# A change to a kernel

A Trainium2 kernel in raw Bass. Each change is traced through the code before it is run; then its result is given, and at the end why.

## The inputs

From the reference program:

~~~python
D_MODEL = 1024
BATCH = 1
SEQ = 256
DEPTH = 1
GRID_W = 64
CTX_LEN = 256
N_HEADS = 8
N_KV_HEADS = 2
HEAD_DIM = 128
ROPE_THETA = 10000.0
Q_BLOCK = 128
CONV_DIM = 512
CONV_WIDTH = 31
FFN_DIM = 2816
FFN_CONV_WIDTH = 3
EPS = 1e-6
Q_DIM = N_HEADS * HEAD_DIM
KV_DIM = N_KV_HEADS * HEAD_DIM
IN_DIM = Q_DIM + 2 * KV_DIM + 2 * CONV_DIM + 2 * D_MODEL
SPLITS = (Q_DIM, Q_DIM + KV_DIM, Q_DIM + 2 * KV_DIM, Q_DIM + 2 * KV_DIM + 2 * CONV_DIM)
CHUNK = 64
HEAD_DIM_2 = 64
H_SB = 8
H_CH = 8
W_SB = H_SB * HEAD_DIM_2
W_CH = H_CH * HEAD_DIM_2
MIX_WIDTH = W_SB + W_CH
LOOKBACK = 8
BAND = (LOOKBACK + 1) * CHUNK
REL_CLIP = 128
D_FF = 2816
PLE_DIM = 256
NEG_INF = -1e30
_drawn_inputs = setup_inputs
def setup_inputs(seed=0):
    out = dict(first_inputs(seed))
    for name, value in second_inputs(seed + 1).items():
        if name != "x":
            out[name + "_2"] = value
    return out
def setup_inputs(seed=0):
    import zlib
    import numpy as np
    out = dict(_drawn_inputs(seed))
    spreads = {}
    factors = {'ctx': 3.254,
     'norm1_g': 8.0,
     'q_norm_g': 8.0,
     'k_norm_g': 8.0,
     'conv_dw_b': 6.132,
     'conv_ln_g': 23.648,
     'conv_ln_b': 23.872,
     'norm2_g': 6.739,
     'ffn_dw_b': 8.0,
     'rel_bias_2': 7.431,
     'g_ffn2_pre_2': 2.803,
     'g_ffn2_post_2': 4.09,
     'g_ple_post_2': 3.073}
    for name, (base, spread) in spreads.items():
        noise = np.random.default_rng([zlib.crc32(name.encode()), seed]).standard_normal(out[name].shape)
        drawn = base * np.exp(spread * noise) if base else spread * noise
        out[name] = __import__('jax').numpy.asarray(drawn.astype(out[name].dtype))
    for name, factor in factors.items():
        out[name] = (out[name] * factor).astype(out[name].dtype)
    return out
~~~

## The kernel

This version passes the check below. Parts that the changes do not touch are left out, as marked.

~~~python
from contextlib import ExitStack
import numpy as np
import concourse.bass as bass
from concourse import mybir
P = 128
D = 1024
KD = D // P
T = 256
TT = T // P
HD = 128
NH = 8
NKV = 2
# ... lines 13 to 17 left out
KF = F // P
NPAIR = KF // 2
# ... lines 20 to 23 left out
CH = 2048
NR = 4
# ... lines 26 to 36 left out
_n = 0
for _name, _rows in VROWS:
# ... lines 39 to 49 left out
for _h in range(NH):
# ... lines 51 to 55 left out
    for _ in range(MOD_PER_HEAD[_h]):
# ... lines 57 to 63 left out
    if _h == 6:
        STAGES.append(("ln_bc", 0, 1))
STAGES += [("pv7", 0, 1), ("convout1", 1, 2)]
ROTATE3 = {f"g{_h}" for _h in range(NH)} | {f"pv{_h}" for _h in range(NH)}
ROTATE3 |= {"ln_mean", "ln_var", "ln_bc", "convout0", "convout1"}
STAGES += [("attnout0", 1, 1), ("attnout1", 1, 1), ("g1b", 0, 2), ("attnout2", 1, 1), ("attnout3", 1, 1)]
# ... lines 70 to 76 stand in the diff
STREAM = [_c for _c in STREAM if _c[0] not in _ahead and not _c[0].startswith("mod")]
_heads = [(_name, 0) for _name in _ahead[:2]]
for _h in range(NH):
    _heads += [(f"{_block}.{_k}", 0) for _head, _block, _k in MOD_AT if _head == _h] + [(_ahead[2 + _h], 0)]
STREAM[_at:_at] = _heads
for _name, _chunks in (("scale2", (("attnout1", 0), ("wout", 0), ("wout", 3), ("up0", 0))),
                       ("gate2", tuple(("down0", _j) for _j in range(4, 8)))):
    for _j, _chunk in enumerate(_chunks):
        STREAM.insert(STREAM.index(_chunk), (_name, _j))
POS = {_chunk: _c for _c, _chunk in enumerate(STREAM)}
TP = 4
# ... lines 88 to 95 stand in the diff
_s = _free = 0
for _name, _nc, _na in STAGES:
    SPLIT[_name], ACC[_name] = _s, len(BANK)
    if _name.startswith("mod"):
        BANK += [MOD_BANK] * _na
        continue
    _s += _nc - WHOLE.get(_name, 0)
# ... lines 103 to 112 stand in the diff
        BANK += [TP + 3, 0, 1, 2]
        _free = 3
        continue
# ... lines 116 to 126 left out
    _banks = 3 if _name in ROTATE3 else NR
    for _ in range(_na):
        BANK.append(_free)
        _free = (_free + 1) % _banks
# ... lines 131 to 137 stand in the diff
def before_in_bank(i):
    last = [next((n for n in range(i - 1, -1, -1) if b in banks_of(n)), None) for b in banks_of(i)]
    return sorted({n for n in last if n is not None})
TOKEN_STAGES = ("kv", "wout", "down0", "down1", "va", "vb", "wout2", "down2", "gate")
USED = []
_u = 0
for _name, _nc, _na in STAGES:
    if _name.startswith("mod"):
        continue
    if _name == "q":
        USED += [("q_used", 2), ("q_used", 3), ("acc_ready", ACC["q"] + 4)]
        continue
# ... lines 150 to 159 stand in the diff
                _u += 1
                USED.append(("chunk_used", _u))
        else:
            USED.append(("acc_ready", ACC[_name] + _na // _nc * (_j + 1)))
FREED = {}
def _freed(stage, sem, first):
    n = {st[0]: st[2] for st in STAGES}[stage]
    for j in range(n):
        FREED[ACC[stage] + j] = (sem, first + j)
for _name in MOD_BLOCKS[1:]:
    FREED[MOD_ACC[_name]] = ("mod_out", MOD_N[_name])
_freed("q", "q_norm", 1)
_freed("kv", "q_norm", 5)
for _j in range(4):
# ... lines 174 to 182 left out
for _j in range(4):
    _freed(f"attnout{_j}", "at_sum", _j + 1)
_freed("g1b", "g1b_done", 1)
_freed("wout", "res_y", 1)
# ... lines 187 to 193 stand in the diff
    _freed(_name, "qk2", 2 * _n + 1)
_freed("kb1", "qk2", 8)
_freed("va", "v2", 1)
_freed("vb", "v2", 3)
for _n in range(2):
# ... lines 199 to 208 stand in the diff
    return (w, 0, 8, c0, 256)
def deep(w, r, c0):
    return (w, r, 4, c0, 512)
# ... lines 212 to 227 left out
for _j in range(2):
    SOURCE[f"convout{_j}"] = [deep("w_conv_out", 0, 512 * _j)]
for _j in range(NH):
    SOURCE[f"g{_j}"] = [square("w_in", G0 + 256 * _j)]
for _b, _name in enumerate(MOD_BLOCKS[1:]):
    for _k in range(KD):
        SOURCE[f"{_name}.{_k}"] = [("w_mod", _k, 1, (_b + 1) * MB * MW, MB * MW)]
for _b, _name in enumerate(DOTS):
    SOURCE[_name] = [("w_mod", 0, KD, (4 + _b) * D + 2 * P * _j, 2 * P) for _j in range(4)]
for _j in range(4):
    SOURCE[f"attnout{_j}"] = [square("w_attn_out", 256 * _j)]
for _n, (_gate, _up) in enumerate(((("w_up", 0), ("w_up", F)), (("w_ffn1_gate_2", 0), ("w_ffn1_up_2", 0)),
                                   (("w_ffn2_gate_2", 0), ("w_ffn2_up_2", 0)))):
    SOURCE[f"up{_n}"] = [square(w, c0 + 256 * _j) for _j in range(NPAIR) for w, c0 in (_gate, _up)]
for _n, _name in enumerate(("w_down", "w_ffn1_down_2", "w_ffn2_down_2")):
# ... lines 243 to 247 left out
glu_sig conv_in conv_dve ln_c ln_sq ln_ve ln_r ln_diag ln_n ln_y ln_hi ln_lo
sc_ready nm_ready p_exp p_rec p_scaled pt_ps pt_done a_hi a_lo g_raw g_sig at_hi at_sum yb_done ya_done mg_full mg_hi mg_lo
diag g1b_done gate_out gate_in res_y res_x ss_half fin_half2 cv_act cv_dve glu_act g_sum up_sum h_full h_hi h_lo
# ... lines 251 to 257 stand in the diff
        def sb(name, shape, dt=F32, where=ctx):
            return where.enter_context(nc.sbuf_tensor(name, shape, dt))
        raw = [sb(f"raw{i}", [P, CH]) for i in range(NR)]
        whi = [sb(f"whi{i}", [P, CH], F32R) for i in range(NR)]
        wlo = [sb(f"wlo{i}", [P, CH], F32R) for i in range(NR)]
        X = sb("X", [P, TT, D])
        phx = ExitStack()
        XN = sb("XN", [P, TT, D], F32, phx)
        FULL = sb("FULL", [P, KD, T], F32, phx)
# ... lines 267 to 274 left out
        xs = sb("x_parts", [P, KD, 2 * T], F32R)
        xhi, xlo = xs[:, :, 0:T], xs[:, :, T:2 * T]
# ... lines 277 to 310 left out
        bc = sb("bc", [P, 3, D])
# ... lines 312 to 314 left out
        phi = sb("p_hi", [P, 2, T], F32R, ph2)
        plo = sb("p_lo", [P, 2, T], F32R, ph2)
        ph2.close()
        ph3 = ExitStack()
        qk2t = [sb(f"qk2_{n}", [P, H2 // 2, T], F32, ph3) for n in ("qa", "ka", "qb", "kb")]
# ... lines 320 to 323 left out
        acc = ctx.enter_context(nc.psum_tensor("acc", [P, 2 * NR, 512], F32))
        tp = acc[:, TP:TP + 4, :]
# ... lines 326 to 335 left out
        def vec(name, n, off=0):
            at = VAT[name] + off
            return vt[:, 0, at:at + n]
        def accb(i):
            return acc[:, BANK[i], :]
        def half(buf, t):
            flat = buf[:, :, :].rearrange("p a b -> p (a b)")
            return flat[:, t * 512:(t + 1) * 512]
# ... lines 344 to 348 left out
        for name, j in STREAM:
            block, _, k = name.partition(".")
# ... lines 351 to 366 left out
        def _(sp):
            def slot_free(c):
                if c >= NR:
                    sem, value = kind[c - NR]
# ... lines 371 to 380 left out
            sp.dma_start(vt[:, :, :], a["vecs"]).then_inc(s["vec_in"], 16)
# ... lines 382 to 394 left out
            sp.dma_start(consts[:, C_FIRST:C_END], a["consts"][:, C_FIRST:C_END]).then_inc(s["rest_in"], 16)
            ring(POS["u", 1])
            sp.dma_start(CTX, a["ctx"].rearrange("(t p) d -> p t d", p=P)).then_inc(s["ctx_in"], 16)
            for name, j in STREAM[POS["u", 2]:]:
# ... lines 399 to 404 left out
                def chunk_load(m, q):
                    sp.dma_start(raw[(c0 + q) % NR][:, :].rearrange("p (a n) -> p a n", a=1),
                                 stream[bass.ds(c0 + 4 * m + q, 1), :, :].rearrange("a p n -> p a n"))\
                        .then_inc(landed[(c0 + q) % NR], 16)
                for q in range(6):
                    slot_free(c0 + q)
# ... lines 411 to 417 stand in the diff
                sp.wait_ge(s["out_x"], j + 1)
                sp.dma_start(a["out"][t * P:(t + 1) * P, b * 512:(b + 1) * 512], X[:, t, b * 512:(b + 1) * 512])\
                    .then_inc(s["out_done"], 16)
            sp.wait_ge(s["out_done"], 16 * 2 * TT)
        @block.gpsimd
        def _(pool):
            n_chain = [0]
            def chain(ins):
                n_chain[0] += 1
                ins.then_inc(s["pool_chain"], 1)
                pool.wait_ge(s["pool_chain"], n_chain[0])
# ... lines 429 to 433 left out
            def power(out, sem):
                pool.tensor_tensor(out, out, minus_half.broadcast_to([P, out.shape[1]]), ALU.pow).then_inc(sem, 1)
            def rsqrt(out, in_, width, sem):
                chain(pool.tensor_scalar(out, in_, 1.0 / width, EPS, ALU.mult, ALU.add))
                power(out, sem)
# ... lines 439 to 465 left out
            def norm(n, tiles=(0, 1)):
# ... lines 467 to 503 left out
            def post(m, n=None):
                for t in range(TT):
                    pool.wait_ge(s["f_ss"], 2 * TT * m + 2 * t + 2)
                    chain(pool.tensor_scalar(fri[:, t:t + 1], fss2[:, 2 * t:2 * t + 1], fss2[:, 2 * t + 1:2 * t + 2],
                                             EPS, ALU.add, ALU.add))
                    power(fri[:, t:t + 1], s["f_ri"])
                    if n is not None:
                        norm(n, (t,))
# ... lines 512 to 540 left out
        def _(pe):
            def chunk_ready(n):
                pe.wait_ge(s["lo_done"], n + 1)
            def bank_free(i):
                for was in before_in_bank(i):
                    sem, value = FREED[was]
                    pe.wait_ge(s[sem], value)
            def product(out, xh, xl, wh, wl, x_stationary, start, stop):
                if x_stationary:
                    pe.matmul(out, xh, wh, start=start, stop=False)
                    pe.matmul(out, xh, wl, start=False, stop=False)
                    return pe.matmul(out, xl, wh, start=False, stop=stop)
                pe.matmul(out, wh, xh, start=start, stop=False)
                pe.matmul(out, wh, xl, start=False, stop=False)
                return pe.matmul(out, wl, xh, start=False, stop=stop)
# ... lines 556 to 639 left out
            def transpose_tokens(n, source, ready="xn_ready", first=None, tiles=range(KD), banks=range(TP, TP + 4)):
# ... lines 641 to 647 left out
            def x_ready(n, b):
                if n in EDGES:
                    pe.wait_ge(s["bx_lo"], 4 * EDGES[n] + b + 1)
                else:
                    pe.wait_ge(s["xlo"], 4 * ((1, 5).index(n)) + b + 1)
            def edge_transposes(n, t):
                pe.wait_ge(s["xn_ready"], TT * n + t + 1)
                for k in EDGE_ORDER:
                    mm = pe.transpose(acc[:, X_BANKS[n] + k // 2, (k % 2) * T + t * P:(k % 2) * T + (t + 1) * P],
                                      XN[:, t, k * P:(k + 1) * P], ident)
                    if k % 2:
                        mm.then_inc(s["bt_act" if k < KD // 2 else "bt_dve"], 1)
# ... lines 660 to 674 left out
            def whole_pair(name, n):
                whole_products(name, n, 0, 0, 0)
                whole_products(name, n, 0, 0, 1)
                whole_products(name, n, 1, 0, 0)
                edge_transposes(n, 1)
                whole_products(name, n, 1, 0, 1)
                for j in range(2):
                    for o in range(2):
                        whole_products(name, n, j, 1, o)
# ... lines 684 to 867 left out
            for j in range(4):
                si, i = SPLIT[f"attnout{j}"], ACC[f"attnout{j}"]
# ... lines 870 to 879 left out
                mm.then_inc(s["acc_ready"], 1)
                if j == 1:
                    pe.wait_ge(s["diag"], 1)
                    for b in range(2):
                        bank_free(ACC["g1b"] + b)
                        pe.matmul(accb(ACC["g1b"] + b), negone, half(XN, 2 + b), start=True, stop=True)\
                            .then_inc(s["acc_ready"], 1)
            def first_tile_of_up():
                pe.wait_ge(s["g1b_done"], 2)
                edge_transposes(2, 0)
# ... lines 890 to 902 stand in the diff
                            x_ready(norm, k // 2)
# ... lines 904 to 925 stand in the diff
            def ffn_down(n):
                token_stage(SPLIT[f"down{n}"], ACC[f"down{n}"], 11, 2, 2, [(hhi, hlo, 0), (hhi, hlo, 1)], KF,
# ... lines 928 to 934 stand in the diff
                edge_transposes(3 + n, 0)
            def before_chunk(n, c):
                pe.wait_ge(s["h_lo"], NPAIR * n + c + 1)
# ... lines 938 to 1072 left out
            mixed(0, 1, [(0, 1), (1, 1)]).then_inc(s["chunk_used"], 1)
            pe.wait_ge(s["b_z"], 2 * H2)
            transpose_tokens(5, MX, tiles=range(KD // 2, KD), banks=MIX_BANKS)
            mixed(1, 1, [(0, 1), (1, 1)]).then_inc(s["chunk_used"], 1)
# ... lines 1077 to 1080 left out
                      [(k, b) for b in range(2) for k in range(2)])
            for b in range(2):
                for c in (2, 3):
# ... lines 1084 to 1102 stand in the diff
                if c == 0:
                    bank_free(i)
                w = [r[si % NR][:, :].rearrange("p (k n) -> p k n", k=2) for r in (whi, wlo)]
# ... lines 1106 to 1110 left out
                if c == 3:
                    mm.then_inc(s["acc_ready"], 1)
            for c in range(4):
# ... lines 1114 to 1116 left out
                pe.wait_ge(s["xlo"], 4 * 2 + c + 1)
                for b in range(2):
                    gate_products(0, b, c)
            for b in range(2):
                for c in range(4):
                    if b == 0:
                        pe.wait_ge(s["xlo"], 4 * 3 + c + 1)
                    gate_products(1, b, c)
        @block.scalar
        def _(act):
            n_split = [0]
            def split(si_slot, raw_slot, landed_at, used):
                act.wait_ge(landed[raw_slot], landed_at)
                if used is not None:
                    act.wait_ge(s[used[0]], used[1])
                act.copy(whi[si_slot][:, :], raw[raw_slot][:, :]).then_inc(s["hi_done"], 1)
            chunk_of = [c for c, (what, _) in enumerate(kind) if what == "lo_done"]
            def splits_to(n):
                while n_split[0] < min(n, N_SPLIT):
                    si = n_split[0]
                    c = chunk_of[si]
                    split(si % NR, c % NR, 16 * (c // NR + 1), USED[si - NR] if si >= NR else None)
                    n_split[0] += 1
            def bank_ready(i):
                act.wait_ge(s["acc_ready"], i + 1)
            def x_hi(n, gain, shift, dst, banks=range(4)):
                for b in banks:
# ... lines 1144 to 1147 left out
                    else:
                        for k in (2 * b, 2 * b + 1):
                            ins = act.activation(dst[:, k, :], ps[:, (k % 2) * T:(k % 2 + 1) * T], ACT.Identity,
                                                 scale=gain[:, k:k + 1], bias=0.0 if shift is None else shift(k))
                    ins.then_inc(s["xhi"], 1)
            def edge_x(n, t, gain, shift=None):
                for k in range(KD // 2):
                    if k % 2 == 0:
                        act.wait_ge(s["bt_act"], 4 * EDGES[n] + 2 * t + k // 2 + 1)
                    at = (k % 2) * T + t * P
                    act.activation(FULL[:, k, t * P:(t + 1) * P], acc[:, X_BANKS[n] + k // 2, at:at + P],
                                   ACT.Identity, scale=gain[:, k:k + 1],
                                   bias=0.0 if shift is None else shift(k)).then_inc(s["xf_act"], 1)
            def edge_hi(n):
                for b in range(4):
                    act.wait_ge(s["xf_act" if b < 2 else "xf_dve"], 8 * EDGES[n] + 4 + 2 * (b % 2) + 2)
                    act.copy(xhi[:, 2 * b:2 * b + 2, :], FULL[:, 2 * b:2 * b + 2, :]).then_inc(s["bx_hi"], 1)
# ... lines 1165 to 1174 left out
            def first_x(k):
                act.wait_ge(s["affine1"], k + 1)
                act.activation(FULL[:, k, :], FULL[:, k, :], ACT.Identity, scale=gainA[:, 0, k:k + 1],
                               bias=modv[:, k, 0:1]).then_inc(s["x0"], 1)
# ... lines 1179 to 1190 left out
            act.activation(FULL[:, 0, :], acc[:, 0, 0:T], ACT.Identity, scale=gainA[:, 0, 0:1],
                           bias=modv[:, 0, 0:1]).then_inc(s["x0"], 1)
# ... lines 1193 to 1280 left out
            for h in range(NH):
# ... lines 1282 to 1307 left out
                if h == 6:
                    act.wait_ge(s["ln_n"], 1)
                    for k in range(KC):
                        ins = act.activation(QT[:, k, :], conv[:, k, :], ACT.Silu, scale=vec("conv_ln_g", 1, k),
                                             bias=vec("conv_ln_b", 1, k))
                    ins.then_inc(s["ln_y"], 1)
                    act.wait_ge(s["ln_y"], 1)
                    act.copy(cvt_hi[:, :, :], QT[:, 0:4, :]).then_inc(s["ln_hi"], 1)
# ... lines 1316 to 1318 left out
            act.activation(XN[:, 0, :], bc[:, 1, :], ACT.Sigmoid).then_inc(s["c_sig"], 1)
# ... lines 1320 to 1323 left out
            for j in range(4):
                i = ACC[f"attnout{j}"]
                bank_ready(i)
                act.copy(FULL[:, 2 * j:2 * j + 2, :], acc[:, BANK[i]:BANK[i] + 2, 0:T]).then_inc(s["at_hi"], 1)
                splits_to(SPLIT["attnout0"] + 4 + j)
                act.wait_ge(s["mg_full"], j + 1)
                act.copy(xhi[:, 2 * j:2 * j + 2, :], FULL[:, 2 * j:2 * j + 2, :]).then_inc(s["mg_hi"], 1)
                if j == 1:
                    act.wait_ge(s["ln_lo"], 1)
                    for b in range(2):
                        bank_ready(ACC["g1b"] + b)
                        act.copy(bc[:, 0, b * 512:(b + 1) * 512], accb(ACC["g1b"] + b)).then_inc(s["g1b_done"], 1)
            splits_to(SPLIT["wout"] + 4)
            edge_x(2, 0, gainA[:, 2, :], lambda k: mod2[:, 8 + k:9 + k])
            splits_to(SPLIT["up0"] + 2)
            edge_x(2, 1, gainA[:, 2, :], lambda k: mod2[:, 8 + k:9 + k])
# ... lines 1340 to 1347 stand in the diff
                          ("acc_ready", i + 2 + o + 1 + 4 * m))
                def pair(j, q, first, gate):
                    if n == 0:
                        for o in range(2):
                            w = 2 * j + o
                            act.activation(half(XN, q)[:, o * T:(o + 1) * T], gate[:, o * T:(o + 1) * T],
                                           ACT.Identity, scale=vt[:, 2, bass.ds(KF + w, 1)],
                                           bias=vt[:, 2, bass.ds(3 * KF + w, 1)]).then_inc(s["cv_act"], 1)
# ... lines 1356 to 1358 left out
                        act.activation(half(XN, 2 + q), half(XN, q), ACT.Gelu_apprx_tanh).then_inc(s["glu_act"], 1)
                    else:
                        act.activation(half(XN, 2 + q), gate, ACT.Silu).then_inc(s["glu_act"], 1)
                        if not first:
                            yield
                    if not first:
                        yield
# ... lines 1366 to 1379 stand in the diff
                n_split[0] = si + 24
            ffn_up(0)
            splits_to(SPLIT["up1"])
            def final_square(t, b):
                act.wait_ge(s["res_x"], 4 + 2 * t + b + 1)
                act.activation(xs[:, 2 * t + b, :], X[:, t, b * 512:(b + 1) * 512], ACT.Square,
                               scale=float(D) ** -0.5, accum_out=fin4[:, 2 * t + b:2 * t + b + 1])\
# ... lines 1387 to 1399 left out
            def post(m, name, tiles=(0, 1), parts=None):
                for j in range(2 * tiles[0], 2 * tiles[-1] + 2) if parts is None else parts:
                    i = ACC[name] + j
                    bank_ready(i)
                    act.activation(half(XN, j), accb(i), ACT.Square, scale=float(D) ** -0.5,
                                   accum_out=fss2[:, j:j + 1]).then_inc(s["f_ss"], 1)
# ... lines 1406 to 1472 left out
            def band_exp(h):
# ... lines 1474 to 1476 left out
                for t, (lo, hi) in enumerate(((0, P), (P, SC))):
                    ins = act.activation(bpt[:, h % 2, lo:hi], bz[:, h % 2, lo:hi], ACT.Exp, scale=-1.0,
                                         bias=bmax[:, 2 * h + t:2 * h + t + 1],
# ... lines 1480 to 1485 left out
            for pair in range(H2 // 2):
                for h in (2 * pair, 2 * pair + 1):
                    act.wait_ge(s["b_tps"], h + 1)
                    if h >= 2:
                        act.wait_ge(s["acc_ready"], ACC[f"band{pair - 1}"] + 1)
                    act.copy(bt[:, h % 2, :], tp[:, 2 + h % 2, 0:SC]).then_inc(s["b_t"], 1)
                if pair + 1 < H2 // 2:
                    band_exp(2 * pair + 2)
# ... lines 1494 to 1514 stand in the diff
            splits_to(SPLIT["gate"] + 4)
            gate_hi(1)
            for t in range(TT):
                for j in (2 * t, 2 * t + 1):
                    i = ACC["gate"] + j
                    bank_ready(i)
                    act.activation(half(XN, j), accb(i), ACT.Sigmoid).then_inc(s["gate_s"], 1)
                    act.wait_ge(s["e_y"], j + 1)
                    act.activation(MX[:, t, (j % 2) * 512:(j % 2 + 1) * 512], half(XN, j), ACT.Square,
                                   scale=float(D) ** -0.5, accum_out=fss2[:, j:j + 1]).then_inc(s["f_ss"], 1)
        @block.vector
        def _(dve):
            n_split, n_chain, n_shift = [0], [0], [0]
            def chain(ins):
                n_chain[0] += 1
                ins.then_inc(s["dve_chain"], 1)
                dve.wait_ge(s["dve_chain"], n_chain[0])
            chunk_of = [c for c, (what, _) in enumerate(kind) if what == "lo_done"]
            def split(slot, raw_slot, n):
                dve.wait_ge(s["hi_done"], n)
                dve.tensor_tensor(wlo[slot][:, :], raw[raw_slot][:, :], whi[slot][:, :], ALU.subtract)\
                    .then_inc(s["lo_done"], 1)
            def splits_to(n):
                while n_split[0] < min(n, N_SPLIT):
                    si = n_split[0]
                    split(si % NR, chunk_of[si] % NR, si + 1)
                    n_split[0] += 1
            def split_half(h):
                si = n_split[0]
# ... lines 1544 to 1551 left out
            def bank_ready(i):
                dve.wait_ge(s["acc_ready"], i + 1)
# ... lines 1554 to 1583 left out
            def edge_x(n, t, gain, shift=None):
                for k in range(KD // 2, KD):
                    if k % 2 == 0:
                        dve.wait_ge(s["bt_dve"], 4 * EDGES[n] + 2 * t + k // 2 - 1)
                    at = (k % 2) * T + t * P
                    to, at = FULL[:, k, t * P:(t + 1) * P], acc[:, X_BANKS[n] + k // 2, at:at + P]
                    if shift is None:
                        ins = dve.tensor_scalar(to, at, gain[:, k:k + 1], None, ALU.mult)
                    else:
                        ins = dve.tensor_scalar(to, at, gain[:, k:k + 1], shift(k), ALU.mult, ALU.add)
                    ins.then_inc(s["xf_dve"], 1)
            def edge_lo(n):
                for b in range(4):
                    dve.wait_ge(s["bx_hi"], 4 * EDGES[n] + b + 1)
                    dve.tensor_tensor(xlo[:, 2 * b:2 * b + 2, :], FULL[:, 2 * b:2 * b + 2, :],
                                      xhi[:, 2 * b:2 * b + 2, :], ALU.subtract).then_inc(s["bx_lo"], 1)
# ... lines 1600 to 1603 left out
            def mod_out(block):
# ... lines 1605 to 1607 left out
                bias = vec("b_mod", 16, 16 * n)
# ... lines 1609 to 1624 left out
            def first_out(k):
                dve.wait_ge(s["mod_ps"], k + 1)
                by_part = modv[:, :, :].rearrange("p (q k) c -> p q k c", q=2)
                bias = vec("b_mod", 16).rearrange("p (q k c) -> p q k c", q=2, c=1)
# ... lines 1629 to 1842 left out
            def residual(name, t, b, gate, first):
# ... lines 1844 to 1846 left out
                dve.tensor_tensor(XN[:, t, at], accb(i), bc[:, gate, at], ALU.mult).then_inc(s["res_y"], 1)
                dve.wait_ge(s["res_y"], n)
                dve.tensor_tensor(X[:, t, at], X[:, t, at], XN[:, t, at], ALU.add).then_inc(s["res_x"], 1)
                dve.wait_ge(s["res_x"], n)
            def half_square(t, b, junk, v, eps, part, sem, out, done):
                if b:
                    dve.wait_ge(s[sem], t + 1)
                    dve.tensor_tensor_reduce(junk, v, v, 1.0 / D, part[:, t:t + 1], ALU.mult, ALU.add,
                                             out[:, t:t + 1]).then_inc(s[done], 1)
                else:
                    dve.tensor_tensor_reduce(junk, v, v, 1.0 / D, eps, ALU.mult, ALU.add,
                                             part[:, t:t + 1]).then_inc(s[sem], 1)
            dve.wait_ge(s["g1b_done"], 2)
            for t in range(TT):
# ... lines 1861 to 1864 left out
                if t == 0:
# ... lines 1866 to 1868 left out
                    chain(dve.scalar_tensor_tensor(gainA[:, 2, :], mod2[:, 16:24], 1.0, vec("norm2_g", 8), ALU.add,
                                                   ALU.mult))
                scale_tokens(2, t, X)
                edge_x(2, t, gainA[:, 2, :], lambda k: mod2[:, 8 + k:9 + k])
# ... lines 1873 to 1879 stand in the diff
                def taps(j, q, gate):
                    for tap, (dst, sr) in enumerate((((1, T), (0, T - 1)), ((0, T - 1), (1, T)))):
                        for o in range(2):
# ... lines 1883 to 1891 left out
                def low_part(j, q):
                    dve.wait_ge(s["h_hi"], pairs + j + 1)
                    dve.tensor_tensor(hlo[:, bass.ds(2 * j, 2), :], half(FULL, q).rearrange("p (o n) -> p o n", o=2),
                                      hhi[:, bass.ds(2 * j, 2), :], ALU.subtract).then_inc(s["h_lo"], 1)
                def add_halves(a, m, dst, sem):
                    dve.wait_ge(s["acc_ready"], a + 4 * m + 1)
                    parts = acc[:, BANK[a]:BANK[a] + 2, :].rearrange("p o (a n) -> p o n a", a=2)
                    dve.tensor_reduce(dst.rearrange("p (o n) -> p o n", o=2), parts, AX, ALU.add)\
# ... lines 1900 to 1911 stand in the diff
                        g, u = i + 2 + 2 * q, i + 3 + 2 * q
                        add_halves(g, m, half(FULL, 2 + q), "g_sum")
                        ahead(m, 2 * q)
                        if n == 0:
# ... lines 1916 to 1922 stand in the diff
                        low_part(j, q)
                n_split[0] = si + 24
            ffn_up(0)
            dve.wait_ge(s["h_full"], NPAIR)
# ... lines 1927 to 1933 left out
            def final_gain(t, b):
                at = slice(b * 512, (b + 1) * 512)
                dve.tensor_tensor(XN[:, t, at], X[:, t, at], bc[:, 2, at], ALU.mult).then_inc(s["fin_g"], 1)
# ... lines 1937 to 1963 left out
            def post(m, name, t, gain, factor, meanwhile=None):
                dve.wait_ge(s["fgain"], 16 * (m + 2))
                for b in range(2):
                    i = ACC[name] + 2 * t + b
                    dve.wait_ge(s["f_ss"], 2 * TT * m + 2 * t + b + 1)
                    dve.scalar_tensor_tensor(XN[:, t, b * 512:(b + 1) * 512], accb(i), factor,
                                             bc[:, gain, b * 512:(b + 1) * 512], ALU.mult, ALU.mult)\
                        .then_inc(s["f_y"], 1)
                if meanwhile is not None:
                    meanwhile()
                dve.wait_ge(s["f_ri"], TT * m + t + 1)
                dve.wait_ge(s["f_y"], 4 * m + 2 * t + 2)
                dve.scalar_tensor_tensor(X[:, t, :], XN[:, t, :], fri[:, t:t + 1], X[:, t, :], ALU.mult, ALU.add)\
                    .then_inc(s["f_x"], 1)
# ... lines 1978 to 2048 left out
            def group_scale(i, sem):
                dve.wait_ge(s["mx_ri"], i + 1)
                for t in range(TT):
                    at = MX[:, t, i * W2:(i + 1) * W2]
                    dve.tensor_scalar(at, at, mri[:, 2 * i + t:2 * i + t + 1], None, ALU.mult).then_inc(s[sem], 1)
# ... lines 2054 to 2076 left out
                dve.tensor_tensor_reduce(junk[:, 0:T], at, at, 1.0 / W2, mssh[:, t:t + 1], ALU.mult, ALU.add,
                                         mss[:, TT + t:TT + t + 1]).then_inc(s["mx_ss"], 1)
                dve.wait_ge(s["mx_ss"], TT + t + 1)
# ... lines 2080 to 2105 stand in the diff
            post(2, "down2", 1, 2, 0.5)
            splits_to(SPLIT["gate"] + 4)
            gate_lo(1)
            dve.wait_ge(s["f_x"], 6)
            dve.wait_ge(s["fgain"], 16 * 5)
# ... lines 2111 to 2117 stand in the diff
                    continue
                dve.wait_ge(s["f_ri"], TT * 3 + t + 1)
                for b in range(2):
                    at = slice(b * 512, (b + 1) * 512)
                    dve.wait_ge(s["out_y"], 2 * t + b + 1)
                    dve.scalar_tensor_tensor(X[:, t, at], half(FULL, 2 * t + b), fri[:, t:t + 1], X[:, t, at],
                                             ALU.mult, ALU.add).then_inc(s["out_x"], 1)
# ... lines 2125 to 2136 left out
        at = ang[t * P:(t + 1) * P]
# ... lines 2138 to 2196 left out
~~~

## The check

Each version is built for the chip and then run in the instruction-level simulator with its race detector on. The run must end, and the outputs must be finite and agree with the reference within bounds. A version can fail by a data race, a semaphore race, a deadlock, NaN or inf, wrong values, a read of memory that it has not written, or a refusal by the build. The simulator fills memory that was never written with NaN and refuses most reads of bytes that still belong to an earlier tile.

## Change 1, to the kernel above

~~~diff
--- before.py
+++ after.py
@@ -70,7 +70,7 @@
 STAGES += [("wout", 4, 4), ("up0", 22, 22), ("down0", 11, 4), ("up1", 22, 22), ("down1", 11, 4)]
 STAGES += [("qa", 2, 2), ("ka", 2, 2), ("va", 2, 2), ("vb", 2, 2), ("stick0", 0, 1), ("qb", 2, 2), ("kb0", 1, 1),
            ("stick1", 0, 1), ("kb1", 1, 1), ("band0", 0, 1), ("band1", 0, 1), ("band2", 0, 1), ("band3", 0, 1),
-           ("wout2", 4, 4), ("up2", 22, 22), ("proj", 1, 0), ("down2", 11, 4), ("gate", 4, 4)]
+           ("wout2", 4, 4), ("proj", 1, 4), ("up2", 22, 22), ("down2", 11, 4), ("gate", 4, 4)]
 STREAM = [(_name, _j) for _name, _nc, _ in STAGES for _j in range(_nc)]
 _ahead = ["g1", "g2"] + [f"g{_h}" for _h in range(3, NH)] + ["convout0", "convout1", "attnout0"]
 _at = STREAM.index(("g0", 0)) + 1
@@ -88,8 +88,9 @@
 UP_BANKS = {"up0": (0, TP), "up1": (TP, 0), "up2": (0, TP)}
 X_BANKS = {2: TP, 3: 0, 4: TP, 6: TP}
 MIX_BANKS = (2, 3, TP, TP + 1)
-WHOLE = {"q": 1, "up0": 2, "up1": 2, "up2": 2, "qa": 2}
-UP_FIRST = {"up0": 2, "up1": TP, "up2": 2}
+WHOLE = {"q": 1, "up0": 2, "up1": 2, "qa": 2}
+UP_FIRST = {"up0": (2, 3), "up1": (TP, TP + 1), "up2": (2, 0)}
+SUMS = {0: 0, 1: NPAIR - 1, 2: 2 * (NPAIR - 1) + 1}
 EDGES = {2: 0, 3: 1, 4: 2, 6: 3}
 EDGE_ORDER = (0, 1, 4, 5, 2, 3, 6, 7)
 SPLIT, ACC, BANK = {}, {}, []
@@ -103,10 +104,10 @@
     if _name == "g0" or _name == "attnout0" or _name.startswith("down"):
         _free = 0
     if _name in UP_BANKS:
-        BANK += [UP_FIRST[_name], UP_FIRST[_name] + 1]
+        BANK += UP_FIRST[_name]
         BANK += [UP_BANKS[_name][_j // 2 % 2] + 2 * (_j % 2) for _j in range(2, _na)]
         continue
-    if _name == "down0":
+    if _name in ("down0", "down2", "gate"):
         BANK += [TP + _j for _j in range(_na)]
         continue
     if _name == "u":
@@ -131,7 +132,7 @@
 N_SPLIT = _s
 MOD_N = {"modB": KD + 1}
 MOD_ACC = {"modB": ACC[f"modB.{KD - 1}"]}
-UP_ACC = {ACC[_name] + _j for _name in UP_BANKS for _j in range(2, 22)}
+UP_ACC = {ACC[_name] + _j for _name in UP_BANKS for _j in range(WHOLE.get(_name, 0), 22)}
 UP_ACC |= {ACC[f"attnout{_j}"] for _j in range(4)}
 def banks_of(i):
     return (BANK[i], BANK[i] + 1) if i in UP_ACC else (BANK[i],)
@@ -150,10 +151,7 @@
     _runs = 1
     for _j in range(WHOLE.get(_name, 0), _nc):
         _per = _nc // _runs
-        if _name == "proj":
-            _u += 1
-            USED.append(("chunk_used", _u))
-        elif _name in TOKEN_STAGES:
+        if _name in TOKEN_STAGES:
             if _j % _per == _per - 1:
                 USED.append(("acc_ready", ACC[_name] + _na // _runs * (_j // _per + 1)))
             else:
@@ -187,7 +185,8 @@
 _freed("down0", "res_y", 5)
 for _n in range(3):
     for _j in range(22):
-        FREED[ACC[f"up{_n}"] + _j] = ("up_sum", (NPAIR - 1) * _n + _j // 2) if _j > 1 else ("h_full", NPAIR * _n + 1)
+        FREED[ACC[f"up{_n}"] + _j] = ("h_full", NPAIR * _n + 1) if _j < WHOLE.get(f"up{_n}", 0) else \
+            ("up_sum", SUMS[_n] + _j // 2)
 for _n, _name in enumerate(("down1", "wout2", "down2")):
     _freed(_name, "f_y", 4 * _n + 1)
 for _n, _name in enumerate(("qa", "ka", "qb", "kb0")):
@@ -199,10 +198,11 @@
     _freed(f"stick{_n}", "stick_o", _n + 1)
 for _n in range(H2 // 2):
     _freed(f"band{_n}", "band_o", _n + 1)
+_freed("proj", "pw_done", 1)
 _freed("gate", "gate_s", 1)
 for _name in ("wout", "down0", "down1", "wout2", "down2", "gate"):
     assert BANK[ACC[_name]] % 2 == 0, _name
-for _first, _next in (("wout", "up0"), ("down0", "up1"), ("down1", "qa"), ("wout2", "up2")):
+for _first, _next in (("wout", "up0"), ("down0", "up1"), ("down1", "qa"), ("wout2", "proj")):
     assert BANK[ACC[_first]] == BANK[ACC[_next]], _next
 U0, G0 = NH * HD + 2 * NKV * HD, NH * HD + 2 * NKV * HD + 2 * CD
 def square(w, c0):
@@ -251,7 +251,7 @@
 fin_sq fin_ss fin_ss2 fin_ri fin_g fin_x f_ss f_ri f_y f_x fgain
 qk2 v2 z_ps z_abs z_exp z_ln sp_raw sp_ready sp_hi sp_lo tri_r arg_ready a_raw a_ready stick_o
 b_ps b_z b_exp b_tps b_t band_o mx_ss mx_half mx_ri mx_scaled
-p_ps pt_hi pt_lo pw_done gate_s e_y out_y out_x dve_chain pool_chain out_done""".split()
+p_ps pt_hi pt_lo pw_done pw_moved x6_act gate_s e_y out_y out_x dve_chain pool_chain out_done""".split()
 def build(nc, a):
     ctx = ExitStack()
     with ctx:
@@ -411,7 +411,7 @@
                     chunk_load(0, q)
                 with sp.Fori(0, 4) as m:
                     for q in range(4):
-                        sp.wait_ge(s["lo_done"], SPLIT[name] + 4 * m + q + 1)
+                        sp.wait_ge(s["lo_done"], SPLIT[name] + 2 - WHOLE.get(name, 0) + 4 * m + q + 1)
                         chunk_load(m, 6 + q)
             for j in range(2 * TT):
                 t, b = j // 2, j % 2
@@ -890,13 +890,31 @@
             token_stage(SPLIT["wout"], ACC["wout"], 4, 2, 2, x_tiles, KD,
                         lambda c: pe.wait_ge(s["mg_lo"], c + 1), tail=4, hook=first_tile_of_up)
             def ffn_up(n):
-                si, i = SPLIT[f"up{n}"], ACC[f"up{n}"] + 2
+                si, i = SPLIT[f"up{n}"] + 2 - WHOLE.get(f"up{n}", 0), ACC[f"up{n}"] + 2
+                def high_products(j, norm=None):
+                    pe.wait_ge(s["hi_done"], si - 2 + j + 1)
+                    bank_free(i - 2 + j)
+                    w = whi[(si - 2 + j) % NR][:, :].rearrange("p (k n) -> p k n", k=KD)
+                    for k in range(KD):
+                        if norm is not None and k % 2 == 0:
+                            x_ready(norm, k // 2)
+                        for o in range(2):
+                            pe.matmul(acc[:, BANK[i - 2 + j] + o, :], w[:, k, o * P:(o + 1) * P], xs[:, k, :],
+                                      start=(k == 0), stop=False)
+                def low_products(j):
+                    chunk_ready(si - 2 + j)
+                    w = wlo[(si - 2 + j) % NR][:, :].rearrange("p (k n) -> p k n", k=KD)
+                    for k in range(KD):
+                        for o in range(2):
+                            mm = pe.matmul(acc[:, BANK[i - 2 + j] + o, T:2 * T], w[:, k, o * P:(o + 1) * P],
+                                           xhi[:, k, :], start=False, stop=(k == KD - 1))
+                    mm.then_inc(s["acc_ready"], 1)
                 def chunk(m, q, norm=None):
-                    pe.wait_ge(s["hi_done"], si + 4 * m + q + 1)
+                    pe.wait_ge(s["lo_done"], si + 4 * m + q + 1)
                     if isinstance(m, int):
                         bank_free(i + q)
                     else:
-                        pe.wait_ge(s["up_sum"], (NPAIR - 1) * n + 2 * m + q // 2 - 1)
+                        pe.wait_ge(s["up_sum"], SUMS[n] + 2 * m + q // 2 - 1)
                     w = [r[(si + q) % NR][:, :].rearrange("p (k n) -> p k n", k=KD) for r in (whi, wlo)]
                     for k in range(KD):
                         if norm is not None and k % 2 == 0:
@@ -904,22 +922,26 @@
                         for o in range(2):
                             pe.matmul(acc[:, BANK[i + q] + o, :], w[0][:, k, o * P:(o + 1) * P], xs[:, k, :],
                                       start=(k == 0), stop=False)
-                    pe.wait_ge(s["lo_done"], si + 4 * m + q + 1)
-                    for k in range(KD):
                         for o in range(2):
                             mm = pe.matmul(acc[:, BANK[i + q] + o, T:2 * T], w[1][:, k, o * P:(o + 1) * P],
                                            xhi[:, k, :], start=False, stop=(k == KD - 1))
                     mm.then_inc(s["acc_ready"], 1)
-                whole_pair(f"up{n}", (2, 3, 6)[n])
+                if n < 2:
+                    whole_pair(f"up{n}", (2, 3)[n])
+                else:
+                    high_products(0, 6)
+                    high_products(1)
+                    low_products(0)
+                    low_products(1)
                 for q in range(4):
-                    chunk(0, q, (2, 3, 6)[n] if q == 0 else None)
+                    chunk(0, q, (2, 3)[n] if n < 2 and q == 0 else None)
                 with pe.Fori(1, 5) as m:
                     for q in range(4):
                         chunk(m, q)
             def gate_transposes(t):
                 pe.wait_ge(s["f_x"], 4 + t + 1)
                 for k in range(KD):
-                    mm = pe.transpose(tp[:, k // 2, (k % 2) * T + t * P:(k % 2) * T + (t + 1) * P],
+                    mm = pe.transpose(acc[:, k // 2, (k % 2) * T + t * P:(k % 2) * T + (t + 1) * P],
                                       X[:, t, k * P:(k + 1) * P], ident)
                     if k % 2:
                         mm.then_inc(s["xt_ps"], 1)
@@ -928,7 +950,7 @@
                             lambda c: before_chunk(n, c), tail=2 if n == 2 else 4, hook=lambda: after_down(n))
             def after_down(n):
                 if n == 2:
-                    pe.wait_ge(s["pw_done"], 4)
+                    pe.wait_ge(s["up_sum"], SUMS[2] + NPAIR - 1)
                     gate_transposes(0)
                     return
                 pe.wait_ge(s["up_sum"], (n + 1) * (NPAIR - 1))
@@ -1084,19 +1106,28 @@
                     mm = mixed(c, 1, [(0, b), (1, b)])
                     if b == 1 and c == 2:
                         mm.then_inc(s["chunk_used"], 1)
+            w_proj = [r[SPLIT["proj"] % NR][:, :].rearrange("p (k n) -> p k n", k=2) for r in (whi, wlo)]
+            def proj_products(t, b, k):
+                i = ACC["proj"] + 2 * t + b
+                if k == 0:
+                    bank_free(i)
+                mm = product(accb(i), phi[:, k, t * P:(t + 1) * P], plo[:, k, t * P:(t + 1) * P],
+                             w_proj[0][:, k, b * 512:(b + 1) * 512], w_proj[1][:, k, b * 512:(b + 1) * 512], True,
+                             k == 0, k == 1)
+                if k == 1:
+                    mm.then_inc(s["acc_ready"], 1)
+            chunk_ready(SPLIT["proj"])
+            for k in range(2):
+                proj_products(0, 0, k)
             edge_transposes(6, 0)
+            for t, b in ((0, 1), (1, 0)):
+                for k in range(2):
+                    proj_products(t, b, k)
+            proj_products(1, 1, 0)
+            pe.wait_ge(s["x6_act"], KD)
+            edge_transposes(6, 1)
+            proj_products(1, 1, 1)
             ffn_up(2)
-            si = SPLIT["proj"]
-            chunk_ready(si)
-            pe.wait_ge(s["up_sum"], 3 * (NPAIR - 1) - 1)
-            w = [r[si % NR][:, :].rearrange("p (k n) -> p k n", k=2) for r in (whi, wlo)]
-            for k in range(2):
-                for t in range(TT):
-                    for b in range(2):
-                        mm = product(tp[:, 2 * t + b, :], phi[:, k, t * P:(t + 1) * P], plo[:, k, t * P:(t + 1) * P],
-                                     w[0][:, k, b * 512:(b + 1) * 512], w[1][:, k, b * 512:(b + 1) * 512], True,
-                                     k == 0, k == 1)
-            mm.then_inc(s["chunk_used"], 1)
             ffn_down(2)
             def gate_products(t, b, c):
                 i, si = ACC["gate"] + 2 * t + b, SPLIT["gate"] + c
@@ -1340,8 +1371,7 @@
             edge_hi(2)
             splits_to(SPLIT["up0"] + 4)
             def ffn_up(n):
-                si, i, c = SPLIT[f"up{n}"], ACC[f"up{n}"], POS[f"up{n}", 0]
-                assert n_split[0] == si + 4
+                si, i, c = SPLIT[f"up{n}"] + 2 - WHOLE.get(f"up{n}", 0), ACC[f"up{n}"], POS[f"up{n}", 0]
                 pairs = NPAIR * n
                 def ahead(m, o):
                     split((si + o) % NR, (c + 2 + o) % NR, 16 * ((c + 2 + o) // NR + 2 + m),
@@ -1366,14 +1396,20 @@
                     act.wait_ge(s["h_full"], pairs + j + 1)
                     act.copy(hhi[:, bass.ds(2 * j, 2), :],
                              half(FULL, q).rearrange("p (o n) -> p o n", o=2)).then_inc(s["h_hi"], 1)
-                act.wait_ge(s["acc_ready"], i + 1)
-                for _ in pair(0, 1, True, accb(i)):
-                    pass
+                if n < 2:
+                    act.wait_ge(s["acc_ready"], i + 1)
+                    for _ in pair(0, 1, True, accb(i)):
+                        pass
+                else:
+                    act.wait_ge(s["g_sum"], SUMS[n])
+                    for o, _ in enumerate(pair(0, 1, False, half(FULL, 3))):
+                        splits_to(si + 3 + o)
+                assert n_split[0] == si + 4
                 with act.Fori(0, 5) as m:
                     for q in range(2):
                         if n == 0:
                             ahead(m, 2 * q)
-                        act.wait_ge(s["g_sum"], (NPAIR - 1) * n + 2 * m + q + 1)
+                        act.wait_ge(s["g_sum"], SUMS[n] + 2 * m + q + 1)
                         for o, _ in enumerate(pair(2 * m + q + 1, q, False, half(FULL, 2 + q))):
                             if n or o:
                                 ahead(m, 2 * q + o)
@@ -1494,21 +1530,47 @@
                     band_exp(2 * pair + 3)
             splits_to(SPLIT["wout2"] + 4)
             x_hi(5, vec("g_out_sb_2", 8), None, xhi, range(2, 4))
+            splits_to(SPLIT["proj"] + 1)
             post(1, "wout2", (0,))
+            splits_to(SPLIT["up2"] + 1)
             post(1, "wout2", (1,))
-            edge_x(6, 0, vec("g_ffn2_pre_2", 8))
             splits_to(SPLIT["up2"] + 2)
-            edge_x(6, 1, vec("g_ffn2_pre_2", 8))
-            edge_hi(6)
+            def x6(k, t, sem):
+                act.activation(FULL[:, k, t * P:(t + 1) * P],
+                               acc[:, X_BANKS[6] + k // 2, (k % 2) * T + t * P:(k % 2) * T + (t + 1) * P],
+                               ACT.Identity, scale=vec("g_ffn2_pre_2", 1, k), bias=0.0).then_inc(s[sem], 1)
+            def x6_hi(b):
+                act.copy(xhi[:, 2 * b:2 * b + 2, :], FULL[:, 2 * b:2 * b + 2, :]).then_inc(s["bx_hi"], 1)
+            def proj_out(t):
+                for b in range(2):
+                    bank_ready(ACC["proj"] + 2 * t + b)
+                    act.copy(bc[:, 0, b * 512:(b + 1) * 512] if t == 0 else half(XN, b),
+                             accb(ACC["proj"] + 2 * t + b)).then_inc(s["pw_done"], 1)
+            for k in EDGE_ORDER:
+                if k % 2 == 0:
+                    act.wait_ge(s["bt_act" if k < KD // 2 else "bt_dve"], 4 * EDGES[6] + k // 2 % 2 + 1)
+                x6(k, 0, "x6_act")
+            proj_out(0)
+            for b in range(4):
+                if b < 2:
+                    act.wait_ge(s["bt_act"], 4 * EDGES[6] + 2 + b + 1)
+                    for k in (2 * b, 2 * b + 1):
+                        x6(k, 1, "x6_act")
+                    act.wait_ge(s["x6_act"], 8 + 2 * b + 2)
+                else:
+                    act.wait_ge(s["xf_dve"], 8 * EDGES[6] + 2 * (b - 2) + 2)
+                x6_hi(b)
+            proj_out(1)
             splits_to(SPLIT["up2"] + 4)
             ffn_up(2)
+            act.wait_ge(s["pw_moved"], 2)
             splits_to(SPLIT["gate"] + 2)
             post(2, "down2", parts=(0, 1, 2))
             def gate_hi(t):
                 for b in range(4):
                     act.wait_ge(s["xt_ps"], 4 * (3 + t) + b + 1)
                     act.copy(xhi[:, 2 * b:2 * b + 2, t * P:(t + 1) * P],
-                             tp[:, b, :].rearrange("p (k n) -> p k n", k=2)[:, :, t * P:(t + 1) * P])\
+                             acc[:, b, :].rearrange("p (k n) -> p k n", k=2)[:, :, t * P:(t + 1) * P])\
                         .then_inc(s["xhi"], 1)
             gate_hi(0)
             post(2, "down2", parts=(3,))
@@ -1873,7 +1935,7 @@
             edge_lo(2)
             splits_to(SPLIT["up0"] + 3)
             def ffn_up(n):
-                si, i, c = SPLIT[f"up{n}"], ACC[f"up{n}"], POS[f"up{n}", 0]
+                si, i, c = SPLIT[f"up{n}"] + 2 - WHOLE.get(f"up{n}", 0), ACC[f"up{n}"], POS[f"up{n}", 0]
                 pairs = NPAIR * n
                 def ahead(m, o):
                     split((si + o) % NR, (c + 2 + o) % NR, si + o + 5 + 4 * m)
@@ -1900,12 +1962,25 @@
                         .then_inc(s[sem], 1)
                 if n == 0:
                     taps(0, 1, accb(i))
-                splits_to(si + 4)
-                dve.wait_ge(s["glu_act"], pairs + 1)
-                dve.wait_ge(s["acc_ready"], i + 2)
-                dve.wait_ge(s["bx_lo"], 4 * EDGES[(2, 3, 6)[n]] + 4)
-                dve.tensor_tensor(half(FULL, 1), accb(i + 1), half(XN, 3), ALU.mult).then_inc(s["h_full"], 1)
-                low_part(0, 1)
+                if n < 2:
+                    splits_to(si + 4)
+                    dve.wait_ge(s["glu_act"], pairs + 1)
+                    dve.wait_ge(s["acc_ready"], i + 2)
+                    dve.wait_ge(s["bx_lo"], 4 * EDGES[(2, 3)[n]] + 4)
+                    dve.tensor_tensor(half(FULL, 1), accb(i + 1), half(XN, 3), ALU.mult).then_inc(s["h_full"], 1)
+                    low_part(0, 1)
+                else:
+                    dve.wait_ge(s["bx_lo"], 4 * EDGES[6] + 4)
+                    splits_to(si + 1)
+                    add_halves(i, 0, half(FULL, 3), "g_sum")
+                    splits_to(si + 2)
+                    add_halves(i + 1, 0, half(FULL, 1), "up_sum")
+                    dve.wait_ge(s["glu_act"], pairs + 1)
+                    dve.wait_ge(s["up_sum"], SUMS[n])
+                    dve.tensor_tensor(half(FULL, 1), half(FULL, 1), half(XN, 3), ALU.mult).then_inc(s["h_full"], 1)
+                    splits_to(si + 3)
+                    low_part(0, 1)
+                    splits_to(si + 4)
                 with dve.Fori(0, 5) as m:
                     for q in range(2):
                         j = 2 * m + q + 1
@@ -1916,7 +1991,7 @@
                             taps(j, q, half(FULL, 2 + q))
                         add_halves(u, m, half(FULL, q), "up_sum")
                         dve.wait_ge(s["glu_act"], pairs + j + 1)
-                        dve.wait_ge(s["up_sum"], (NPAIR - 1) * n + 2 * m + q + 1)
+                        dve.wait_ge(s["up_sum"], SUMS[n] + 2 * m + q + 1)
                         dve.tensor_tensor(half(FULL, q), half(FULL, q), half(XN, 2 + q), ALU.mult)\
                             .then_inc(s["h_full"], 1)
                         ahead(m, 2 * q + 1)
@@ -2080,26 +2155,39 @@
             group_scale(1, "xn_ready")
             splits_to(SPLIT["wout2"] + 4)
             x_lo(5, vec("g_out_sb_2", 8), None, xhi, xlo, range(2, 4))
+            splits_to(SPLIT["proj"] + 1)
             post(1, "wout2", 0, 1, 1.0)
             norm_tile(5, 0, "f_x", TT + 1)
-            post(1, "wout2", 1, 1, 1.0, lambda: edge_x(6, 0, vec("g_ffn2_pre_2", 8)))
+            post(1, "wout2", 1, 1, 1.0)
             norm_tile(5, 1, "f_x", TT + 2)
-            edge_x(6, 1, vec("g_ffn2_pre_2", 8))
-            edge_lo(6)
-            splits_to(SPLIT["up2"] + 3)
+            def x6(b):
+                dve.wait_ge(s["bt_dve"], 4 * EDGES[6] + 2 + b - 1)
+                for k in (2 * b, 2 * b + 1):
+                    dve.tensor_scalar(FULL[:, k, P:T], acc[:, X_BANKS[6] + k // 2, (k % 2) * T + P:(k % 2) * T + T],
+                                      vec("g_ffn2_pre_2", 1, k), None, ALU.mult).then_inc(s["xf_dve"], 1)
+            def x6_lo(b):
+                dve.wait_ge(s["bx_hi"], 4 * EDGES[6] + b + 1)
+                dve.tensor_tensor(xlo[:, 2 * b:2 * b + 2, :], FULL[:, 2 * b:2 * b + 2, :],
+                                  xhi[:, 2 * b:2 * b + 2, :], ALU.subtract).then_inc(s["bx_lo"], 1)
+            x6(2)
+            x6_lo(0)
+            x6(3)
+            for b in range(1, 4):
+                x6_lo(b)
+            splits_to(SPLIT["up2"] + 2)
             ffn_up(2)
             splits_to(SPLIT["down2"] + 4)
-            dve.wait_ge(s["chunk_used"], USED[SPLIT["proj"]][1])
+            dve.wait_ge(s["pw_done"], 4)
             dve.wait_ge(s["h_lo"], 3 * NPAIR)
-            for q in range(4):
-                dve.tensor_copy(half(FULL, q), tp[:, q, :]).then_inc(s["pw_done"], 1)
+            for b in range(2):
+                dve.tensor_copy(half(FULL, 2 + b), half(XN, b)).then_inc(s["pw_moved"], 1)
             splits_to(SPLIT["gate"] + 2)
             def gate_lo(t):
                 for b in range(4):
                     dve.wait_ge(s["xhi"], 4 * (2 + t) + b + 1)
                     at = slice(t * P, (t + 1) * P)
                     dve.tensor_tensor(xlo[:, 2 * b:2 * b + 2, at],
-                                      tp[:, b, :].rearrange("p (k n) -> p k n", k=2)[:, :, at],
+                                      acc[:, b, :].rearrange("p (k n) -> p k n", k=2)[:, :, at],
                                       xhi[:, 2 * b:2 * b + 2, at], ALU.subtract).then_inc(s["xlo"], 1)
             post(2, "down2", 0, 2, 0.5)
             gate_lo(0)
@@ -2111,7 +2199,8 @@
             for j in range(2 * TT):
                 t, at = j // 2, slice(j % 2 * 512, (j % 2 + 1) * 512)
                 dve.wait_ge(s["gate_s"], j + 1)
-                dve.tensor_tensor(half(XN, j), half(XN, j), half(FULL, j), ALU.mult).then_inc(s["e_y"], 1)
+                dve.tensor_tensor(half(XN, j), half(XN, j), bc[:, 0, at] if t == 0 else half(FULL, j), ALU.mult)\
+                    .then_inc(s["e_y"], 1)
                 dve.wait_ge(s["e_y"], j + 1)
                 dve.tensor_tensor(half(FULL, j), half(XN, j), bc[:, 1, at], ALU.mult).then_inc(s["out_y"], 1)
                 if j % 2 == 0:
~~~

### Trace

1. Hunks in order.
- `STAGES`: `proj` moves before `up2` and gets 4 accumulators.
- `WHOLE` loses `up2`; `UP_FIRST["up2"] = (2, 0)`; `SUMS = {0: 0, 1: 10, 2: 21}` (`NPAIR` = 11).
- `down2` and `gate` take banks 4..7. `UP_ACC` includes `up2` 0 and 1 (two banks each).
- `USED`: `proj` becomes an ordinary stage. `FREED` uses `SUMS`; `proj` is freed by `pw_done`. The assert pairs `wout2` with `proj`.
- New semaphores `pw_moved`, `x6_act`. The SP loop wait shifts by `2 - WHOLE`.
- PE: `high_products`, `low_products`, interleaved `chunk`, `gate_transposes` into banks 0..3, new `after_down` wait, `proj_products` around `edge_transposes(6, ·)`.
- ACT: `ffn_up(2)` prologue, `x6`, `x6_hi`, `proj_out` into `bc[:, 0]` and `half(XN, 0/1)`, `gate_hi`.
- DVE: `ffn_up(2)` prologue, `x6`, `x6_lo`, copies into `half(FULL, 2/3)`, `gate_lo`, final product.

2. Banks. The old assert gave `BANK[ACC["wout2"]] == UP_FIRST["up2"] == 2`. The old `down2` reset `_free = 0` and used banks 0..3, while `tp` held `proj`; `wout2` rotates over `NR` = 4 banks: 2, 3, 0, 1, and `_free` returns to 2. `proj` takes 2, 3, 0, 1 and the new assert holds. `up2` 0 uses banks 2-3, `up2` 1 banks 0-1, 2 uses 4-5, 3 uses 6-7. `down2` and `gate` start at 4, even.

3. `up_sum`/`g_sum` counts. After `up0` and `up1` both stand at 20; the new prologue makes 21 = `SUMS[2]`. `FREED` for `up2` 1 is `up_sum` 21, for j=21 it is 31. Loop m=1, q=0 (accumulator 6, banks 4-5) waits 21+2+0-1 = 22, the sum of pair 1. Last trip m=4, q=3 waits 29; accumulator 21 follows 17, freed at 21+8 = 29. `add_halves(i, 0)` waits `acc_ready` i+1, given by `low_products(0)`. The counts agree.

4. PSUM flags. `high_products(0)` starts banks 2, 3 and `high_products(1)` banks 0, 1; the low parts add into columns T:2T without `start`. No two groups share a bank; the interleaved `chunk` at k=0 starts each bank before adding. `proj_products(1, 1, ·)` in bank 1 is split by transposes into banks 4..7 only.

5. Weight ring. Let U = `SPLIT["up2"]`, si = U+2, `proj` split U-1. ACT's split of U waits `USED[U-4]` (`wout2` chunk 1), U+1 waits `wout2` chunk 2; both are met before `post(1, "wout2", (1,))` matters. U+2 waits the end of `wout2`; U+3 waits `USED[proj]` = `acc_ready` `ACC["proj"]+4`, already awaited in `proj_out(1)`. In `pair(0, 1, False, ...)` two yields split U+4 and U+5, waiting `acc_ready` i+1 and i+2; `n_split` ends at si+4 and the assert holds. DVE splits U, U+1 before `ffn_up(2)`, which `low_products` need. PE `chunk(0, 0)` waits `lo_done` U+3, from `splits_to(si + 1)`. No cycle. SP waits `lo_done` U+3 at m=0, q=0 to load chunk c0+6 over the slot of chunk c0+2, split U+2: correct.

6. Can `edge_transposes(6, 1)` collide with tile-0 reads in banks 4..7? ACT now does all eight tile-0 reads, and PE has `pe.wait_ge(s["x6_act"], KD)`. `bt_act` waits: 13, 14, then 15, 16; `bt_dve` 13, 14 on ACT, then DVE 12+2+2-1 = 15 and 16. `xf_dve` stands at 24; waits are 26 and 28. ACT reads banks 4, 5 and DVE banks 6, 7 for tile 1. Do later writes to 4..7 (`chunk(0, 0)`) follow these reads? `high_products(0, 6)` waits `bx_lo` 16, which follows `bx_hi` 16, which follows `x6_act` 12 and `xf_dve` 28. Closed.

7. `bc[:, 0]` written by `proj_out(0)`. Its readers as gate 0 belong to `wout`; the posts printed use gains 1 and 2. The `fgain` loads are left out, so a conflict there cannot be traced.

8. `half(XN, 0/1)` (token tile 0 of `XN`) written by `proj_out(1)`. Earlier readers: `edge_transposes(6, 0)`, before the `acc_ready` awaited; DVE's `post` for t=0, before `norm_tile(5, 0)`. Later writers during `up2`: for n=2 `pair` writes only `half(XN, 2 + q)`, and DVE's `taps` run under `n == 0`. DVE copies after `pw_done` 4 and `h_lo` 33; the target `half(FULL, 2/3)` was last read by Silu, covered by the `glu_act` wait of j=10. ACT overwrites `XN` in `post(2, ...)` after `pw_moved` 2. DVE's own `post(2)` write waits `f_ss`, which follows that wait. Silu into `half(XN, 3)` follows the tile-1 transposes through `g_sum` 21.

9. `half(FULL, 3)` and `half(FULL, 1)` in the prologue: these cover the first 2048 floats, k = 0..7 rows of 256 up to index 7. `dve.wait_ge(s["bx_lo"], 16)` precedes the writes. In the loop, q=0 writes `half(FULL, 0)` after `add_halves`; q=1 rewrites `half(FULL, 3)` after the `glu_act` wait and `half(FULL, 1)` after `low_part(0, 1)`. That read has `h_lo` as its increment; between lie `splits_to(si + 4)` and the q=0 body. The `add_halves(u)` wait on `acc_ready` does not derive from `h_lo`, but the DVE `up_sum` waits in between are on later DVE instructions, which the in-order queue completes afterwards.

10. `gate_transposes(0)` into banks 0..3 after `up_sum` 21+10 = 31. Which accumulators last used banks 0..3? For `up2`, j//2 even maps to base 0: j = 20, 21 use banks 0-1 and 2-3. They are read by `g_sum` 31 and `up_sum` 31; the old 4..7 users are j = 18, 19. `up_sum` 31 covers bank 2-3 and the earlier DVE reduce of 0-1. Enough. `down2` in 4..7: `bank_free` gives `up_sum` 30. `gate` in 4..7 is freed by `f_y` 9..12. Transposes for t=1 against tile-0 reads of banks 0..3: PE waits `f_x` 6, issued by DVE after `gate_lo(0)`, which waited `xhi` for ACT's reads.

11. `proj` bank frees. `bank_free(proj 0..3)` waits `f_y` 5..8. `proj_products(1, 0)` needs `f_y` 7: DVE `post(1, "wout2", 1)` needs `f_ss` from ACT, issued before the `x6` block, and behind splits U, U+1 only. `high_products(0)` needs `pw_done` 2, `high_products(1)` `pw_done` 4, given after `x6_hi(3)`. `edge_transposes(6, 1)` needs `x6_act` 8 and `xn_ready`, neither behind `proj_out(0)`, whose banks finish earlier. No cycle. The old place of the wait for `phi`/`plo` is among lines left out.

12. Removed `chunk_used` increment: `_u` drops it in `USED` too, so `down2` and `gate` counts shift together. DVE's `x6` reads `vec("g_ffn2_pre_2")`, as `edge_x` did. DVE `x6` writes `FULL[:, 4..7, P:T]`, ACT the other columns.

13. `x6_hi(b)` reads tile-0 columns written by ACT itself. For b=0 the wait `x6_act` 10 covers all eight, so b=2, 3 are covered as well.

14. Weighing. Counts, banks and waits close on the printed lines. The riskiest new accesses are the parked projection in `half(XN, 0/1)`, closed by `act.wait_ge(s["pw_moved"], 2)`, and the tile-1 transposes, closed by `pe.wait_ge(s["x6_act"], KD)`. The `fgain` writes to `bc` and the `phi` readiness remain unseen. The version is expected to pass.

Verdict before the run: it passes the check (chance of passing: 70 in 100).

### Result

The version passed the check. It also gave the right result on a Trainium2 chip.

## Why change 1 passed

A near version failed with a data race:

~~~text
PsumBankConflict: PSUM bank conflict (core 0): PE WRITE(acc) and the earlier Activation READ(acc) both use PSUM bank 4, partitions 0-31, and nothing orders them: the earlier instruction is Activation instruction #465 and engine PE is only synchronized with Activation instructions through #462.
Prior Instruction I-6253 : ACT Activation out=[dt.float32@FULL_set+256:[[2048, 128], [1, 128]]] in=[dt.float32@acc_set+2304:[[4096, 128], [1, 128]], 0, dt.float32@vt_set+41:[[384, 128], [1, 1]], 0] func=ActivationFunctionType.Identity  update:S[x6_act]++1
[cut]
~~~

From that version to this one:

~~~diff
--- before.py
+++ after.py
@@ -1125,4 +1125,5 @@
                     proj_products(t, b, k)
             proj_products(1, 1, 0)
+            pe.wait_ge(s["x6_act"], KD)
             edge_transposes(6, 1)
             proj_products(1, 1, 1)
~~~

The change moves all eight tile-0 reads of the norm-6 transposes to ScalarE: `for k in EDGE_ORDER` runs `x6(k, 0, "x6_act")` out of `acc[:, X_BANKS[6] + k // 2, ...]`, banks 4 to 7. `edge_transposes(6, 1)` then writes the tile-1 columns of the same banks. Its own wait, on `xn_ready`, likely comes from DVE's `norm_tile(5, 1, ...)`, whose body is left out, and says nothing about ScalarE's reads. The rule comes from the Trainium skill, "PSUM — Partial Sum Buffer": two engines on one bank and quadrant collide even at disjoint columns, so the guard goes by bank. `pe.wait_ge(s["x6_act"], KD)` holds the PE until all eight reads have completed.

The near version lacks only that line. Its message names I-6253, an Identity activation that increments `x6_act`. It reads `acc_set+2304` = 4·512 + 256, which is bank 4 at column `T`. It writes `FULL_set+256`, so k = 1 and t = 0. The PE write is cut from the message; it is likely the k = 0 transpose of `edge_transposes(6, 1)` into bank 4, columns 128 to 256, which are different bytes of the same bank.

In the kernel before the change, ScalarE read only banks 4 and 5 through `edge_x`; the PE waits that guarded them likely stand in `whole_products`, which is left out.

The trace in hindsight. Step 6 decided it, closing the tile-1 transposes with `pe.wait_ge(s["x6_act"], KD)`, the line the near version lacks. Step 9 is false in "these cover the first 2048 floats": `half(FULL, 1)` is floats 512 to 1023 (k = 2, 3), and `half(FULL, 3)` is 1536 to 2047 (k = 6, 7). The `bx_lo` 16 wait still covers both. Step 11 is false in "behind splits U, U+1 only": ScalarE issues `post(1, "wout2", (1,))` after splits U-1 and U, and split U+1 follows it in `splits_to(SPLIT["up2"] + 2)`; no cycle arises either way. Step 2's banks rest partly on left-out lines. The pass settles the open doubts of steps 7 and 11: the race detector found no conflict between the `fgain` loads and `bc[:, 0]`, and `phi`/`plo` were ready.

To carry over. When a change moves PSUM reads to another engine or moves the PE writes that follow them, check that the next PE write into the same bank is ordered after the completion of those reads, for instance by a wait on the reading engine's completion count or on a count that follows it, even where the columns are disjoint.
